# A change to a kernel

A Trainium2 kernel in raw Bass. Each change is traced through the code before it is run; then its result is given, and at the end why.

## The inputs

From the reference program:

~~~python
D_MODEL = 1024
BATCH = 1
SEQ = 1024
DEPTH = 1
RET_HEADS = 4
RET_QK_DIM = D_MODEL // RET_HEADS
RET_V_DIM = 2 * RET_QK_DIM
RET_QK_WIDTH = RET_HEADS * RET_QK_DIM
RET_V_WIDTH = RET_HEADS * RET_V_DIM
RET_CHUNK = 128
ROPE_BASE = 10000.0
LRU_WIDTH = D_MODEL
LRU_BLOCK = 256
LRU_BLOCKS = LRU_WIDTH // LRU_BLOCK
LRU_CONV = 4
LRU_C = 8.0
FFN_HIDDEN = ((8 * D_MODEL // 3 + 255) // 256) * 256
FFN_CONV = 3
NORM_EPS = 1e-6
GN_EPS = 1e-5
IN_SIZES = (RET_QK_WIDTH, RET_QK_WIDTH, RET_V_WIDTH, RET_V_WIDTH, LRU_WIDTH, LRU_WIDTH, D_MODEL, D_MODEL)
IN_WIDTH = sum(IN_SIZES)
SPLIT_POINTS = [int(v) for v in np.cumsum(IN_SIZES)[:-1]]
kernel_name = "hybrid_retention_rglru_convffn"
_drawn_inputs = setup_inputs
def setup_inputs(seed: int = 0) -> dict:
    key = jax.random.key(seed)
    ks = jax.random.split(key, 24)
    f = jnp.float32
    def nrm(k, shape, scale):
        return jax.random.normal(k, shape, f) * scale
    u = jax.random.uniform(ks[12], (DEPTH, LRU_WIDTH), f, 0.9, 0.999)
    a0 = u ** (1.0 / LRU_C)
    return {
        "x": nrm(ks[0], (BATCH, SEQ, D_MODEL), 1.0),
        "in_norm_g": 1.0 + nrm(ks[1], (DEPTH, D_MODEL), 0.02),
        "w_in": nrm(ks[2], (DEPTH, D_MODEL, IN_WIDTH), D_MODEL ** -0.5),
        "ret_gn_g": 1.0 + nrm(ks[3], (DEPTH, RET_V_WIDTH), 0.02),
        "w_ret_o": nrm(ks[4], (DEPTH, RET_V_WIDTH, D_MODEL), RET_V_WIDTH ** -0.5),
        "lru_conv_w": nrm(ks[5], (DEPTH, LRU_CONV, LRU_WIDTH), LRU_CONV ** -0.5),
        "lru_conv_b": nrm(ks[6], (DEPTH, LRU_WIDTH), 0.02),
        "lru_w_a": nrm(ks[7], (DEPTH, LRU_BLOCKS, LRU_BLOCK, LRU_BLOCK), LRU_BLOCK ** -0.5),
        "lru_b_a": nrm(ks[8], (DEPTH, LRU_BLOCKS, LRU_BLOCK), 0.02),
        "lru_w_i": nrm(ks[9], (DEPTH, LRU_BLOCKS, LRU_BLOCK, LRU_BLOCK), LRU_BLOCK ** -0.5),
        "lru_b_i": nrm(ks[10], (DEPTH, LRU_BLOCKS, LRU_BLOCK), 0.02),
        "lru_a_param": jnp.log(a0) - jnp.log1p(-a0),
        "w_rnn_o": nrm(ks[13], (DEPTH, LRU_WIDTH, D_MODEL), LRU_WIDTH ** -0.5),
        "w_out": nrm(ks[14], (DEPTH, D_MODEL, D_MODEL), D_MODEL ** -0.5),
        "ffn_norm_g": 1.0 + nrm(ks[15], (DEPTH, D_MODEL), 0.02),
        "w_up": nrm(ks[16], (DEPTH, D_MODEL, 2 * FFN_HIDDEN), D_MODEL ** -0.5),
        "ffn_conv_w": nrm(ks[17], (DEPTH, FFN_CONV, 2 * FFN_HIDDEN), FFN_CONV ** -0.5),
        "ffn_conv_b": nrm(ks[18], (DEPTH, 2 * FFN_HIDDEN), 0.02),
        "w_down": nrm(ks[19], (DEPTH, FFN_HIDDEN, D_MODEL), FFN_HIDDEN ** -0.5),
        "final_norm_g": 1.0 + nrm(ks[20], (D_MODEL,), 0.02),
    }
def setup_inputs(seed=0):
    import zlib
    import numpy as np
    out = dict(_drawn_inputs(seed))
    spreads = {}
    factors = {'in_norm_g': 3.117,
     'ret_gn_g': 8.0,
     'lru_b_a': 54.286,
     'lru_b_i': 40.632,
     'ffn_norm_g': 11.371,
     'ffn_conv_b': 11.302,
     'final_norm_g': 8.7,
     'lru_conv_b': 3.65}
    for name, (base, spread) in spreads.items():
        noise = np.random.default_rng([zlib.crc32(name.encode()), seed]).standard_normal(out[name].shape)
        drawn = base * np.exp(spread * noise) if base else spread * noise
        out[name] = __import__('jax').numpy.asarray(drawn.astype(out[name].dtype))
    for name, factor in factors.items():
        out[name] = (out[name] * factor).astype(out[name].dtype)
    return out
~~~

## The kernel

This version passes the check below. Parts that the changes do not touch are left out, as marked.

~~~python
import concourse.bass as bass
from concourse import mybir
F32 = mybir.dt.float32
F32R = mybir.dt.float32r
ALU = mybir.AluOpType
ACT = mybir.ActivationFunctionType
P = 128
D = 1024
S = 1024
KT = D // P
HALF = 512
HEADS = 4
CHUNK = 128
NCH = S // CHUNK
QK = 256
VD = 512
BC = 256
BE = KT * BC
IN_W = 10240
FFN = 2816
GROUPS = FFN // BC
LRU_BLOCKS = 4
NORM_EPS = 1e-6
GN_EPS = 1e-5
HI, LO = 0, 1
XR_PAIRS, GR_PAIRS, V_PAIRS, QK_PAIRS, G_PAIRS, M_PAIRS = (0, 2), (2, 4), (4, 8), (8, 12), (12, 16), (16, 20)
PAIR_RNNO = IN_W // BC // 2
PAIR_RETO = PAIR_RNNO + 2
PAIR_OUT = PAIR_RETO + HEADS
PAIR_FFN = PAIR_OUT + 2
COL = {XR_PAIRS: 6144, GR_PAIRS: 6144, V_PAIRS: 0, QK_PAIRS: -4096, G_PAIRS: -2048, M_PAIRS: 0}
PRM = {}
# ... lines 33 to 37 left out
PRM_W = _at
CON = {"vscale": 0, "gam": 4, "gam2": 8, "chunk": 12}
CON_W = 16
def build(nc, a):
    ds = bass.ds
    top = [nc.sbuf_base + (-nc.sbuf_base) % 64]
    def at(name, shape, dt, offset):
        n = 4
        for x in shape[1:]:
            n *= x
        assert offset + n <= nc.sbuf_top, (name, offset + n - nc.sbuf_top)
        return nc.alloc_sbuf_tensor_at(name, shape, dt, offset=offset), offset + n
    def fixed(name, shape, dt=F32):
        t, top[0] = at(name, shape, dt, top[0])
        return t
    raw = fixed("raw", [P, 2, BE])
# ... lines 54 to 62 left out
    A = top[0] + (-top[0]) % 64
    B = A + 64 * 1024
    C = B + 64 * 1024
# ... lines 66 to 107 left out
    ps = nc.alloc_psum_tensor("ps", [P, 8, HALF], F32)
    scr = nc.dram_tensor("scr", [IN_W, S], F32, kind="Internal").ap()
    scr_v = nc.dram_tensor("scr_v", [S, HEADS * VD], F32, kind="Internal").ap()
    scr_y = nc.dram_tensor("scr_y", [D, S], F32, kind="Internal").ap()
    scr_r = nc.dram_tensor("scr_r", [D, S], F32, kind="Internal").ap()
    ROW_Q, ROW_K, ROW_G, ROW_XC, ROW_GR, ROW_MR, ROW_MN = 0, 1024, 4096, 6144, 7168, 8192, 9216
# ... lines 114 to 123 left out
    sem = {n: nc.alloc_semaphore(n) for n in names}
    raw_in, w_hi, w_split, blk = ([sem[n + "0"], sem[n + "1"]] for n in ("raw", "whi", "wsp", "blk"))
    ost_ready, stored = [sem["ost0"], sem["ost1"]], [sem["sto0"], sem["sto1"]]
    def load_block(sp_, pair, slot, first, second):
        sp_.wait_ge(w_split[slot], pair + 1)
        for dst, src in (first, second):
            sp_.dma_start(dst, src).then_inc(raw_in[slot], 16)
    def load_columns(sp_, pair, slot, w, col):
        r = raw[:, slot, :].rearrange("p (k c) -> p k c", k=KT)
        v = w.rearrange("(k p) n -> p k n", p=P)
        load_block(sp_, pair, slot, *((r[:, 4 * q:4 * q + 4, :], v[:, 4 * q:4 * q + 4, ds(col, BC)]) for q in range(2)))
    def load_rows(sp_, pair, slot, w, row):
        r = raw[:, slot, :].rearrange("p (k c) -> p k c", k=2)
        load_block(sp_, pair, slot, *((r[:, k, :], w[ds(row + k * P, P), :]) for k in range(2)))
    def split_hi(act, pair, slot, n=BE):
        act.wait_ge(raw_in[slot], pair * 32 + 32)
        act.wait_ge(blk[slot], pair + 1)
        act.activation(ws[:, slot, HI, 0:n], raw[:, slot, 0:n], ACT.Copy).then_inc(w_hi[slot], 1)
    def split_lo(dve, pair, slot, n=BE):
        dve.wait_ge(w_hi[slot], pair + 1)
        dve.tensor_tensor(ws[:, slot, LO, 0:n], raw[:, slot, 0:n], ws[:, slot, HI, 0:n].bitcast(F32),
                          ALU.subtract).then_inc(w_split[slot], 1)
    def alone(eng):
        eng.sem_inc(sem["alone"], 1)
    def block_ready(pe, pair, slot):
        pe.wait_ge(w_split[slot], pair + 2)
    def split_after(f, eng, pair, slot):
        f(eng, pair, 1) if slot == 0 else f(eng, pair + 1, 0)
    def mm3(pe, out, w, x, first, last):
        pe.matmul(out, w(HI), x(HI), start=first, stop=False, skip_group_check=True)
        pe.matmul(out, w(HI), x(LO), start=False, stop=False, skip_group_check=True)
        return pe.matmul(out, w(LO), x(HI), start=False, stop=last, skip_group_check=True)
    def feature_jobs(pe, slot, src, bank0, before, done):
        w = ws[:, slot, :, :].rearrange("p a (k c) -> p a k c", k=KT)
        for job in range(4):
            half, m = job // 2, job % 2
            before(job)
            for k in range(KT):
                last = mm3(pe, ps[:, bank0 + job, :], lambda q: w[:, q, k, m * P:(m + 1) * P],
                           lambda q: src[:, q, k, half * HALF:(half + 1) * HALF], k == 0, k == KT - 1)
            last.then_inc(done if job < 3 else blk[slot], 1)
    def token_jobs(pe, slot, src, bank0, before, done):
        w = ws[:, slot, :, :].rearrange("p a (k c) -> p a k c", k=KT)
        for job in range(4):
            before(job)
            for t in (2 * job, 2 * job + 1):
                for k in range(KT):
                    last = mm3(pe, ps[:, bank0 + job, (t % 2) * BC:(t % 2 + 1) * BC],
                               lambda q: src[:, q, k, t * P:(t + 1) * P], lambda q: w[:, q, k, :],
                               k == 0, k == KT - 1)
            last.then_inc(done if job < 3 else blk[slot], 1)
    def norm_scale_act(act, src, waits, ss_sem, std_sem, out, half):
        for t in range(4 * half, 4 * half + 4):
            waits(t)
            act.activation(out(t), src[:, t, :], ACT.Square, accum_out=rms_ss[:, t:t + 1]).then_inc(ss_sem, 1)
        act.wait_ge(ss_sem, 4 * half + 4)
        cols = slice(4 * half, 4 * half + 4)
        act.activation(rms_rs[:, cols], rms_ss[:, cols], ACT.Sqrt, scale=1.0 / D,
                       bias=eps_norm[:, 0:1]).then_inc(std_sem, 1)
    def norm_apply_dve(dve, src, dst, std_sem, rs_sem, xn_sem, half):
        cols = slice(4 * half, 4 * half + 4)
        dve.wait_ge(std_sem, half + 1)
        dve.reciprocal(rms_rs[:, cols], rms_rs[:, cols]).then_inc(rs_sem, 1)
        dve.wait_ge(rs_sem, half + 1)
        for t in range(4 * half, 4 * half + 4):
            dve.tensor_scalar(dst[:, t, :], src[:, t, :], rms_rs[:, t:t + 1], None, ALU.mult).then_inc(xn_sem, 1)
    def turn_bank(n):
        return n if n < 8 else 4 + n % 4
# ... lines 192 to 202 left out
    def first_block(pe, slot_jobs, src_turn, sems):
        def before(job):
            if job == 0:
                pe.wait_ge(sems[2], 8)
            if job == 2:
                turn_pe(pe, range(8, 16), src_turn, *sems)
                pe.wait_ge(sems[2], 16)
        slot_jobs(before)
    def turn_hi(act, n, dst, g, ps_sem, hi_sem):
        half, k = n // 8, n % 8
        act.wait_ge(ps_sem, n + 1)
        act.activation(dst[:, HI, k, half * HALF:(half + 1) * HALF], ps[:, turn_bank(n), :], ACT.Copy,
                       scale=prm[:, g + k:g + k + 1]).then_inc(hi_sem, 1)
    def turn_lo(dve, n, dst, g, hi_sem, sp_sem):
        half, k = n // 8, n % 8
        cols = slice(half * HALF, (half + 1) * HALF)
        dve.wait_ge(hi_sem, n + 1)
        dve.scalar_tensor_tensor(out=dst[:, LO, k, cols], in0=ps[:, turn_bank(n), :], scalar=prm[:, g + k:g + k + 1],
                                 in1=dst[:, HI, k, cols].bitcast(F32), op0=ALU.mult, op1=ALU.subtract).then_inc(sp_sem, 1)
    eps_norm = sp[:, 6, 0:1]
    eps_gn = sp[:, 6, 1:2]
    rate = [sp[:, 3, :], sp[:, 4, :], sp[:, 5, :]]
    def reto_parts(h, j):
        if j == 0:
            return [(h - 1, 0, t) for t in (6, 7)]
        if j < 5:
            return [(h - 1, 1, 2 * (j - 1) + q) for q in range(2)]
        return [(h, 0, 2 * (j - 5) + q) for q in range(2)]
    def reto_number(hh, seg, t):
        return hh * 16 + (seg * 8 + t)
    def stage_base(lo):
        return 0 if lo == XR_PAIRS[0] else 4 * (G_PAIRS[0] - XR_PAIRS[1])
    def previous(h, j):
        return (h, j - 1) if j else (h - 1, 7)
    block = nc.Block()
    with block:
        @block.sync
        def _(sp_):
            x_t = a["x"].rearrange("b (t p) d -> p (b t) d", p=P)
            for t in range(KT):
# ... lines 243 to 247 left out
            w_in = a["w_in"][0]
            def section(pairs, lo=None):
                with sp_.Fori(pairs[0] if lo is None else lo, pairs[1]) as i:
                    for slot in range(2):
                        load_columns(sp_, i, slot, w_in, i * (2 * BC) + (slot * BC + COL[pairs]))
# ... lines 253 to 292 left out
                    for slot in range(2):
                        sp_.wait_ge(stored[slot], 16 * PAIR_RNNO)
                else:
                    sp_.wait_ge(sem["sg_used"], 4 * n)
                sp_.dma_start(stg[:, :, :], scr[ROW_MN + n * BC:ROW_MN + (n + 1) * BC, :].rearrange(
                    "(m p) s -> p m s", p=P)).then_inc(sem["sg_in"], 16)
            def load_reto(h):
                rows = a["w_ret_o"][0][ds(h * VD, VD), :].rearrange("(k p) n -> p k n", p=P)
                for slot in range(2):
                    r = raw[:, slot, :].rearrange("p (k c) -> p k c", k=4)
                    load_block(sp_, PAIR_RETO + h, slot,
                               *((r[:, 2 * q:2 * q + 2, :], rows[:, 2 * q:2 * q + 2, slot * HALF:(slot + 1) * HALF])
                                 for q in range(2)))
            for slot in range(2):
                sp_.wait_ge(blk[slot], PAIR_RNNO + 1)
            tokens = scr_v.rearrange("(c p) n -> p c n", p=P)
            def chunk_load(h, j):
                r = h * 8 + j
                slot = j % 2
                if not (isinstance(r, int) and r < 2):
                    sp_.wait_ge(sem["qsp"], r - 1)
                cols = slice(j * CHUNK, (j + 1) * CHUNK)
                for n, row in ((0, ROW_Q), (1, ROW_K)):
                    sp_.dma_start(qkv[:, slot, n * QK:(n + 1) * QK].rearrange("p (m c) -> p m c", m=2),
                                  scr[ds(h * QK + row, QK), cols].rearrange("(m p) c -> p m c", p=P)
                                  ).then_inc(sem[f"qr{slot}"], 16)
                sp_.dma_start(qkv[:, slot, 2 * QK:], tokens[:, j, ds(h * VD, VD)]).then_inc(sem[f"qr{slot}"], 16)
            def gate_load(h, j):
                r = h * 8 + j
                slot, cols = j % 2, slice(j * CHUNK, (j + 1) * CHUNK)
                if not (isinstance(r, int) and r < 2):
                    sp_.wait_ge(sem["y_done"], r - 1)
                sp_.dma_start(gch[:, slot, :, :], scr[ds(h * VD + ROW_G, VD), cols].rearrange("(m p) c -> p m c", p=P)
                              ).then_inc(sem[f"gr{slot}"], 16)
            chunk_load(0, 0)
            load_reto(0)
            for j in range(1, NCH):
                chunk_load(0, j)
                gate_load(0, j - 1)
            with sp_.Fori(1, HEADS) as h:
                for j in range(NCH):
                    chunk_load(h, j)
                    gate_load(*previous(h, j))
                    if j == 1:
                        load_reto(h)
            gate_load(HEADS - 1, 7)
            for slot in range(2):
                sp_.wait_ge(stored[slot], 16 * PAIR_RETO)
            w_o = a["w_out"][0]
            for n in range(16):
                half, t = n // 8, n % 8
# ... lines 344 to 351 left out
                if n == 5:
                    load_columns(sp_, PAIR_OUT, 1, w_o, BC)
            sp_.wait_ge(sem["acc"], 16 * HEADS)
            for t in range(0, KT, 4):
                sp_.dma_start(x1[:, t:t + 4, :], x_t[:, t:t + 4, :]).then_inc(sem["x_re"], 16)
# ... lines 357 to 380 left out
        def _(pool):
            pool.memset(sp[:, 6, 0:1], NORM_EPS).then_inc(sem["ini"], 1)
            pool.memset(sp[:, 6, 1:2], GN_EPS).then_inc(sem["ini"], 1)
            def store(pair, slot, dst):
                pool.wait_ge(ost_ready[slot], pair + 1)
                pool.dma_start(dst, ost[:, slot, :, :] if len(dst.shape) == 3 and dst.shape[1] == 2 else
                               ost[:, slot, :, :].rearrange("p m (t c) -> p (m t) c", c=BC)).then_inc(stored[slot], 16)
            def rows(pairs):
                with pool.Fori(*pairs) as i:
                    for slot in range(2):
                        store(i, slot, scr[ds(i * (2 * BC) + (slot * BC + COL[pairs]), BC), :].rearrange(
                            "(m p) s -> p m s", p=P))
# ... lines 393 to 402 left out
            rows(QK_PAIRS)
            rows(G_PAIRS)
            rows(M_PAIRS)
            for slot in range(2):
                pool.wait_ge(blk[slot], PAIR_RNNO + 1)
            pool.memset(yacc[:, :, :], 0.0).then_inc(sem["yz"], 1)
            for n in range(4):
                store(PAIR_RNNO + n // 2, n % 2, scr_r[n * BC:(n + 1) * BC, :].rearrange("(m p) s -> p m s", p=P))
            def lo_parts(h, j):
                r, slot = h * 8 + j, j % 2
                pool.wait_ge(sem["qhi"], r + 1)
                pool.tensor_tensor(qkvs[:, slot, LO, :], qkv[:, slot, :], qkvs[:, slot, HI, :].bitcast(F32),
                                   ALU.subtract).then_inc(sem["qsp"], 1)
            for j in range(NCH):
                lo_parts(0, j)
            with pool.Fori(1, HEADS) as h:
                for j in range(NCH):
                    lo_parts(h, j)
            for n in range(16):
                half, t = n // 8, n % 8
                pool.wait_ge(sem[f"mx_in{n % 4}"], 32 * (n // 4 + 1))
                pool.wait_ge(sem["acc"], 16 * (HEADS - 1) + 8 * half + t + 1)
                pool.tensor_tensor(msg[:, n % 4, :], msg[:, n % 4, :], yacc[:, t, half * HALF:(half + 1) * HALF],
                                   ALU.mult).then_inc(sem["mx_mul"], 1)
        @block.tensor
        def _(pe):
# ... lines 429 to 433 left out
            def evac_wait(pairs, i, slot):
                base = 0 if pairs in (XR_PAIRS, GR_PAIRS) else 8 * (G_PAIRS[0] - GR_PAIRS[1])
                return lambda job: pe.wait_ge(sem["evac"], i * 8 + (4 * slot + job + 1 - base))
            def section(pairs, lo=None):
                with pe.Fori(pairs[0] if lo is None else lo, pairs[1]) as i:
                    for slot in range(2):
                        block_ready(pe, i, slot)
                        feature_jobs(pe, slot, actv, 4 * slot, evac_wait(pairs, i, slot), sem["job"])
            block_ready(pe, 0, 0)
            first_block(pe, lambda before: feature_jobs(pe, 0, actv, 0, before, sem["job"]), xn_in, in_sems)
            block_ready(pe, 0, 1)
            feature_jobs(pe, 1, actv, 4, lambda job: None, sem["job"])
# ... lines 446 to 454 left out
                               sem["job"])
# ... lines 456 to 475 left out
                                                        i * 4 + (2 * slot + job // 2 + 1 - 4 * QK_PAIRS[0])), sem["job"])
# ... lines 477 to 481 left out
            for n in range(4):
                slot = n % 2
                block_ready(pe, PAIR_RNNO + n // 2, slot)
                feature_jobs(pe, slot, yr, 4 * slot,
                             lambda job: pe.wait_ge(sem["sg_used"], 4 * n - 7 + job) if n >= 2 else None, sem["job"])
            pe.wait_ge(sem["sg_used"], 16)
            def q_(slot, m):
                return lambda p: qkvs[:, slot, p, m * P:(m + 1) * P]
            def k_(slot, m):
                return lambda p: qkvs[:, slot, p, QK + m * P:QK + (m + 1) * P]
            def v_(slot):
                return lambda p: qkvs[:, slot, p, 2 * QK:]
            def scores(h, j):
                r, slot = h * 8 + j, j % 2
                pe.wait_ge(sem["qsp"], r + 1)
                if not (isinstance(r, int) and r < 2):
                    pe.wait_ge(sem["sc_mk"], r - 1)
                for m in range(2):
                    last = mm3(pe, ps[:, 0, slot * P:(slot + 1) * P], k_(slot, m), q_(slot, m), m == 0, m == 1)
                last.then_inc(sem["sc_ps"], 1)
                if not (isinstance(r, int) and r < 1):
                    pe.wait_ge(sem["km_done"], r)
                for p in range(2):
                    for m in range(2):
                        last = pe.transpose(ps[:, 1, p * QK + m * P:p * QK + (m + 1) * P],
                                            k_(slot, m)(p).bitcast(F32), ident[:, :])
                last.then_inc(sem["kt_ps"], 1)
            def outs(h, j):
                r, slot = h * 8 + j, j % 2
                pe.wait_ge(sem["sc_sp"], r + 1)
                if not (isinstance(r, int) and r < 1):
                    pe.wait_ge(sem["on_done"], r)
                last = mm3(pe, ps[:, 2, :], lambda p: scs[:, slot, p, :], v_(slot), True, j == 0)
                if j:
                    pe.wait_ge(sem["s_sp"], h * 7 + j)
                    for m in range(2):
                        last = mm3(pe, ps[:, 2, :], q_(slot, m), lambda p: sts[:, 1 - slot, p, m, :], False, m == 1)
                last.then_inc(sem["o_done"], 1)
            def update(h, j):
                r, slot = h * 8 + j, j % 2
                pe.wait_ge(sem["km_done"], r + 1)
                if not (isinstance(r, int) and r < 1):
                    pe.wait_ge(sem["t_done"], h * 7 + j)
                for m in range(2):
                    last = mm3(pe, ps[:, 3 + m, :], lambda p: ktm[:, slot, p, m * P:(m + 1) * P], v_(slot), True, True)
                last.then_inc(sem["u_ps"], 1)
            def reto(hh, seg, t):
                n = reto_number(hh, seg, t)
                slot = t // 4
                if t == 0:
                    pe.wait_ge(sem["y_sp"], hh * 8 + (4 * seg + 4))
                if t % 4 == 0 and seg == 0:
                    block_ready(pe, hh + PAIR_RETO, slot)
                if not (isinstance(n, int) and n < 2):
                    pe.wait_ge(sem["acc"], n - 1)
                w = ws[:, slot, :, :].rearrange("p a (k c) -> p a k c", k=4)
                for k in range(4):
                    last = mm3(pe, ps[:, 6 + t % 2, :], lambda p: w[:, p, k, (t % 4) * P:(t % 4 + 1) * P],
                               lambda p: yh[:, seg, p, k, :], k == 0, k == 3)
                last.then_inc(blk[slot] if seg == 1 and t % 4 == 3 else sem["reto"], 1)
            def turn_out(h, j):
                r, slot = h * 8 + j, j % 2
                pe.wait_ge(sem["on_done"], r + 1)
                if not (isinstance(r, int) and r < 1):
                    pe.wait_ge(sem["y_done"], r)
                for m in range(4):
                    last = pe.transpose(ps[:, 5, m * P:(m + 1) * P], on[:, slot, m * P:(m + 1) * P], ident[:, :])
                last.then_inc(sem["ont_ps"], 1)
            def step(h, j):
                first = isinstance(h, int)
                scores(h, j)
                if not (first and j == 0):
                    outs(*previous(h, j))
                if j < 7:
                    update(h, j)
                parts = [] if first and j < 5 else reto_parts(h, j)
                for n in parts[:1]:
                    reto(*n)
                if not (first and j == 0):
                    turn_out(*previous(h, j))
                for n in parts[1:]:
                    reto(*n)
            for j in range(NCH):
                step(0, j)
            with pe.Fori(1, HEADS) as h:
                for j in range(NCH):
                    step(h, j)
            outs(HEADS - 1, 7)
            reto(HEADS - 1, 0, 6)
            reto(HEADS - 1, 0, 7)
            turn_out(HEADS - 1, 7)
            for t in range(8):
                reto(HEADS - 1, 1, t)
            pe.wait_ge(sem["acc"], 16 * HEADS)
            for n in range(4):
                slot = n % 2
                block_ready(pe, PAIR_OUT + n // 2, slot)
                def before(job):
                    if n == 0 and job in (0, 2):
                        pe.wait_ge(sem["mx_sp"], 8 + 4 * job)
                    if n >= 2:
                        pe.wait_ge(sem["x1_done"], 4 * n - 7 + job)
                token_jobs(pe, slot, mix, 4 * slot, before, sem["job"])
            pe.wait_ge(sem["x1_done"], 16)
            ffn_sems = (sem["xn2"], sem["tr2_ps"], sem["n2_sp"])
            turn_pe(pe, range(8), xn1, *ffn_sems)
            def up(g, pair, slot, val):
                block_ready(pe, pair, slot)
                def before(job):
                    if not (isinstance(g, int) and g < 2):
                        pe.wait_ge(sem["d_add"], g * 16 + (8 + 4 * val + job + 1 - 32))
                feature_jobs(pe, slot, mix, 4 * val, before, sem["gv_job"])
# ... lines 594 to 610 left out
            def group(i, u):
                g = i * 2 + (1 + u) if not isinstance(i, int) else 2 * i + 1 + u
                c = 3 * u
                ps_ = [(i * 3 + (PAIR_FFN + 1 + (c + q) // 2), (c + q) % 2) for q in range(3)]
                up(g, *ps_[0], 0)
                up(g, *ps_[1], 1)
                down(g - 1, *ps_[2], u)
# ... lines 618 to 627 left out
        def _(act):
# ... lines 629 to 642 left out
            def job_wait(pair, slot, job):
                if job < 3:
                    act.wait_ge(sem["job"], pair * 6 + (3 * slot + job + 1))
                else:
                    act.wait_ge(blk[slot], pair + 2)
# ... lines 648 to 658 left out
            def evac_ost(i, slot, func, base):
                act.wait_ge(stored[slot], i * 16)
                for job in range(4):
                    half, m = job // 2, job % 2
                    job_wait(i, slot, job)
                    act.activation(ost[:, slot, m, half * HALF:(half + 1) * HALF], ps[:, 4 * slot + job, :],
                                   func).then_inc(sem["evac"], 1)
                act.wait_ge(sem["evac"], i * 8 + (4 * slot + 4 + 8 + base))
                act.sem_inc(ost_ready[slot], 1)
            def to_ost(lo, hi, func):
                with act.Fori(lo, hi) as i:
                    for slot in range(2):
                        split_after(split_hi, act, i, slot)
                        evac_ost(i, slot, func, 0)
# ... lines 673 to 676 left out
            def evac_v(i, slot, jobs):
                n = i - V_PAIRS[0]
                for job in jobs:
                    job_wait(i, slot, job)
                    act.activation(ost[:, slot, job // 2, (job % 2) * HALF:(job % 2 + 1) * HALF], ps[:, job, :], ACT.Copy,
                                   scale=con[:, n:n + 1]).then_inc(sem["v_evac"], 1)
                if 3 in jobs:
                    act.wait_ge(sem["v_evac"], 8 * n + 4 * slot + 4 + 4)
                    act.sem_inc(ost_ready[slot], 1)
# ... lines 686 to 736 left out
            for n in range(4):
                split_after(split_hi, act, PAIR_RNNO + n // 2, n % 2)
            def hi_parts(h, j):
                r, slot = h * 8 + j, j % 2
                act.wait_ge(sem[f"qr{slot}"], h * (48 * 4) + 48 * (j // 2 + 1))
                if not (isinstance(r, int) and r < 2):
                    act.wait_ge(sem["o_done"], r - 1)
                act.activation(qkvs[:, slot, HI, :], qkv[:, slot, :], ACT.Copy).then_inc(sem["qhi"], 1)
            def normalise(h, j):
                r, slot = h * 8 + j, j % 2
                act.wait_ge(sem["h_var"], r + 1)
                act.activation(hn[:, slot, 9:10], hn[:, slot, 8:9], ACT.Sqrt).then_inc(sem["h_std"], 1)
                if not (isinstance(r, int) and r < 2):
                    act.wait_ge(sem["ont_ps"], r - 1)
                act.wait_ge(sem["h_nb"], r + 1)
                act.activation(on[:, slot, :], ps[:, 2, :], ACT.Identity, scale=hn[:, slot, 11:12],
                               bias=hn[:, slot, 12:13]).then_inc(sem["on_done"], 1)
            def y_hi(h, j):
                r, slot = h * 8 + j, j % 2
                seg = j // 4
                act.wait_ge(sem["y_done"], r + 1)
                if j % 4 == 0 and not isinstance(h, int):
                    act.wait_ge(sem["acc"], h * 16 + (8 * seg - 8))
                if j % 4 == 0 and isinstance(h, int) and h > 0:
                    act.wait_ge(sem["acc"], h * 16 + 8 * seg - 8)
                act.activation(yh[:, seg, HI, :, (j % 4) * CHUNK:(j % 4 + 1) * CHUNK], ych[:, slot, :, :],
                               ACT.Copy).then_inc(sem["y_hi"], 1)
            def step(h, j, following):
                r, slot = h * 8 + j, j % 2
                first = isinstance(h, int)
                act.wait_ge(sem["kt_ps"], r + 1)
                act.activation(ktm[:, slot, :, :], ps[:, 1, :].rearrange("p (a c) -> p a c", a=2),
                               ACT.Copy).then_inc(sem["km_done"], 1)
                act.wait_ge(sem["sc_mk"], r + 1)
                act.activation(scs[:, slot, HI, :], sc[:, slot, :], ACT.Copy).then_inc(sem["sc_hi"], 1)
                if following:
                    hi_parts(*following)
                if not (first and j == 0):
                    normalise(*previous(h, j))
                if (j == 3 and not first) or j == 5:
                    split_hi(act, h + PAIR_RETO, 0 if j == 3 else 1)
                if j < 7:
                    act.wait_ge(sem["t_done"], h * 7 + (j + 1))
                    alone(act)
                    act.activation(sts[:, slot, HI, :, :], stt[:, :, :], ACT.Copy,
                                   scale=con[:, ds(h + CON["chunk"], 1)]).then_inc(sem["s_hi"], 1)
                if not (first and j == 0):
                    y_hi(*previous(h, j))
            hi_parts(0, 0)
            for j in range(7):
                step(0, j, (0, j + 1))
            with act.Fori(1, HEADS) as h:
                step(h - 1, 7, (h, 0))
                for j in range(7):
                    step(h, j, (h, j + 1))
            step(HEADS - 1, 7, None)
            normalise(HEADS - 1, 7)
            y_hi(HEADS - 1, 7)
            split_hi(act, PAIR_OUT, 0)
            for n in range(16):
                half, t = n // 8, n % 8
                act.wait_ge(sem["mx_f"], n + 1)
                act.activation(mix[:, HI, t, half * HALF:(half + 1) * HALF], mxf[:, n % 2, :],
                               ACT.Copy).then_inc(sem["mx_hi"], 1)
                if n == 7:
                    split_hi(act, PAIR_OUT, 1)
            for n in range(1, 4):
                split_after(split_hi, act, PAIR_OUT + n // 2, n % 2)
            for half in range(2):
                norm_scale_act(act, x1, lambda t: act.wait_ge(sem["x1_done"], 12 + t // 2 + 1), sem["ss2"], sem["std2"],
                               lambda t: xn1[:, t, :], half)
                for n in range(8 * half, 8 * half + 8):
                    turn_hi(act, n, mix, PRM["ffn_g"], sem["tr2_ps"], sem["n2_hi"])
# ... lines 810 to 820 left out
            def silu_gate(g):
                for m in range(2):
                    act.wait_ge(sem["conv_done"], g * 4 + (m + 1))
                    act.activation(gt[:, m, :], gt[:, m, :], ACT.Silu).then_inc(sem["g_silu"], 1)
            def act_hi(g, hslot):
                act.wait_ge(sem["a_mul"], g + 1)
                if not (isinstance(g, int) and g < 2):
                    act.wait_ge(sem["d_add"], g * 16 - 16)
                act.activation(hact[:, hslot, HI, :, :], vt[:, :, :], ACT.Copy).then_inc(sem["a_hi"], 1)
# ... lines 830 to 851 left out
            def row_complete(t):
                act.wait_ge(sem["d_add"], 16 * (GROUPS - 1) + 2 * t + 2)
                if t >= 2:
                    act.wait_ge(sem["ss3"], t - 1)
# ... lines 856 to 862 left out
        def _(dve):
# ... lines 864 to 875 left out
            def job_wait(pair, slot, job):
                if job < 3:
                    dve.wait_ge(sem["job"], pair * 6 + (3 * slot + job + 1))
                else:
                    dve.wait_ge(blk[slot], pair + 2)
            def stage_ready(i, slot, m, base):
                dve.wait_ge(sem["evac"], i * 8 + (4 * slot + 3 + m + 8 - base))
# ... lines 883 to 917 left out
            def small(ins):
                ins.then_inc(sem["l_st"], 1)
                spn[0] += 1
                dve.wait_ge(sem["l_st"], spn[0])
# ... lines 922 to 1003 left out
            for n in range(4):
# ... lines 1005 to 1015 left out
                dve.sem_inc(ost_ready[slot], 1)
            def stats(h, j):
                r, slot = h * 8 + j, j % 2
                dve.wait_ge(sem["o_done"], r + 1)
                dve.bn_stats(hn[:, slot, 0:6], ps[:, 2, :]).then_inc(sem["h_st"], 1)
                dve.wait_ge(sem["h_st"], r + 1)
                alone(dve)
                dve.bn_aggr(hn[:, slot, 6:8], hn[:, slot, 0:6]).then_inc(sem["h_ag"], 1)
                dve.wait_ge(sem["h_ag"], r + 1)
                dve.tensor_scalar(hn[:, slot, 8:9], hn[:, slot, 7:8], con[:, ds(h + CON["gam2"], 1)], eps_gn[:, 0:1],
                                  ALU.mult, ALU.add).then_inc(sem["h_var"], 1)
            def coefficients(h, j):
                r, slot = h * 8 + j, j % 2
                dve.wait_ge(sem["h_std"], r + 1)
                dve.reciprocal(hn[:, slot, 10:11], hn[:, slot, 9:10]).then_inc(sem["h_rec"], 1)
                dve.wait_ge(sem["h_rec"], r + 1)
                dve.tensor_scalar(hn[:, slot, 11:12], hn[:, slot, 10:11], con[:, ds(h + CON["gam"], 1)], None,
                                  ALU.mult).then_inc(sem["h_rs"], 1)
                dve.wait_ge(sem["h_rs"], r + 1)
                dve.scalar_tensor_tensor(out=hn[:, slot, 12:13], in0=hn[:, slot, 6:7], scalar=-1.0,
                                         in1=hn[:, slot, 11:12], op0=ALU.mult, op1=ALU.mult).then_inc(sem["h_nb"], 1)
            def gate(h, j):
                r, slot = h * 8 + j, j % 2
                if not (isinstance(r, int) and r < 2):
                    dve.wait_ge(sem["y_sp"], r - 1)
                dve.wait_ge(sem["ont_ps"], r + 1)
                dve.wait_ge(sem[f"gr{slot}"], h * 64 + 16 * (j // 2 + 1))
                dve.tensor_tensor(ych[:, slot, :, :], ps[:, 5, :].rearrange("p (m c) -> p m c", m=4), gch[:, slot, :, :],
                                  ALU.mult).then_inc(sem["y_done"], 1)
            def gate_lo(h, j):
                r, slot = h * 8 + j, j % 2
                seg, cols = j // 4, slice((j % 4) * CHUNK, (j % 4 + 1) * CHUNK)
                dve.wait_ge(sem["y_hi"], r + 1)
                dve.tensor_tensor(yh[:, seg, LO, :, cols], ych[:, slot, :, :], yh[:, seg, HI, :, cols].bitcast(F32),
                                  ALU.subtract).then_inc(sem["y_sp"], 1)
            def accumulate(hh, seg, t):
                if seg == 1 and t % 4 == 3:
                    dve.wait_ge(blk[t // 4], hh + (PAIR_RETO + 2))
                else:
                    dve.wait_ge(sem["reto"], hh * 14 + (8 * seg + t + 1 - (seg == 1 and t > 3)))
                cols = slice(seg * HALF, (seg + 1) * HALF)
                dve.tensor_tensor(yacc[:, t, cols], yacc[:, t, cols], ps[:, 6 + t % 2, :], ALU.add).then_inc(sem["acc"], 1)
            def step(h, j):
                r, slot = h * 8 + j, j % 2
                first = isinstance(h, int)
                before = not (first and j == 0)
                parts = [] if first and j < 5 else reto_parts(h, j)
                dve.wait_ge(sem["sc_ps"], r + 1)
                if not (first and j < 2):
                    dve.wait_ge(sem["sc_sp"], r - 1)
                dve.tensor_tensor(sc[:, slot, :], ps[:, 0, slot * P:(slot + 1) * P], mask[:, :],
                                  ALU.mult).then_inc(sem["sc_mk"], 1)
                dve.wait_ge(sem["sc_hi"], r + 1)
                dve.tensor_tensor(scs[:, slot, LO, :], sc[:, slot, :], scs[:, slot, HI, :].bitcast(F32),
                                  ALU.subtract).then_inc(sem["sc_sp"], 1)
                if before:
                    stats(*previous(h, j))
                    coefficients(*previous(h, j))
                if j < 7:
                    if not (first and j == 0):
                        dve.wait_ge(sem["s_sp"], h * 7 + j)
                    dve.wait_ge(sem["u_ps"], h * 7 + (j + 1))
                    if j:
                        for m in range(2):
                            last = dve.scalar_tensor_tensor(out=stt[:, m, :], in0=stt[:, m, :],
                                                            scalar=con[:, ds(h + CON["chunk"], 1)],
                                                            in1=ps[:, 3 + m, :], op0=ALU.mult, op1=ALU.add)
                    else:
                        last = dve.tensor_copy(stt[:, :, :], ps[:, 3:5, :])
                    last.then_inc(sem["t_done"], 1)
                for n in parts[:1]:
                    accumulate(*n)
                if (j == 3 and not first) or j == 5:
                    split_lo(dve, h + PAIR_RETO, 0 if j == 3 else 1)
                if j < 7:
                    dve.wait_ge(sem["s_hi"], h * 7 + (j + 1))
                    dve.scalar_tensor_tensor(out=sts[:, slot, LO, :, :], in0=stt[:, :, :],
                                             scalar=con[:, ds(h + CON["chunk"], 1)],
                                             in1=sts[:, slot, HI, :, :].bitcast(F32), op0=ALU.mult,
                                             op1=ALU.subtract).then_inc(sem["s_sp"], 1)
                if before:
                    gate(*previous(h, j))
                for n in parts[1:]:
                    accumulate(*n)
                if before:
                    gate_lo(*previous(h, j))
            dve.wait_ge(sem["yz"], 1)
            for j in range(NCH):
                step(0, j)
            with dve.Fori(1, HEADS) as h:
                for j in range(NCH):
                    step(h, j)
            stats(HEADS - 1, 7)
            coefficients(HEADS - 1, 7)
            accumulate(HEADS - 1, 0, 6)
            accumulate(HEADS - 1, 0, 7)
            gate(HEADS - 1, 7)
            gate_lo(HEADS - 1, 7)
            def mixed(n):
                dve.wait_ge(sem["mx_mul"], n + 1)
                if n >= 2:
                    dve.wait_ge(sem["mx_sp"], n - 1)
                dve.tensor_tensor(mxf[:, n % 2, :], msg[:, n % 4, :], mrb[:, n % 4, :], ALU.add).then_inc(sem["mx_f"], 1)
            def mixed_lo(n):
                half, t = n // 8, n % 8
                cols = slice(half * HALF, (half + 1) * HALF)
                dve.wait_ge(sem["mx_hi"], n + 1)
                dve.tensor_tensor(mix[:, LO, t, cols], mxf[:, n % 2, :], mix[:, HI, t, cols].bitcast(F32),
                                  ALU.subtract).then_inc(sem["mx_sp"], 1)
            for t in range(8):
                accumulate(HEADS - 1, 1, t)
                mixed(t)
                if t:
                    mixed_lo(t - 1)
            split_lo(dve, PAIR_OUT, 0)
            for n in range(8, 16):
                mixed(n)
                mixed_lo(n - 1)
                if n == 9:
                    split_lo(dve, PAIR_OUT, 1)
            mixed_lo(15)
            dve.wait_ge(sem["x_re"], 32)
            for n in range(4):
                pair, slot = PAIR_OUT + n // 2, n % 2
                if n:
                    split_after(split_lo, dve, pair, slot)
                for job in range(4):
                    if job < 3:
                        dve.wait_ge(sem["job"], 6 * PAIR_RETO + 3 * n + job + 1)
                    else:
                        dve.wait_ge(blk[slot], pair + 2)
                    o = x1[:, 2 * job:2 * job + 2, n * BC:(n + 1) * BC]
# ... lines 1148 to 1167 left out
            def multiply(g):
                dve.wait_ge(sem["g_silu"], g * 2 + 2)
                dve.wait_ge(sem["conv_done"], g * 4 + 4)
                dve.tensor_tensor(vt[:, :, :], vt[:, :, :], gt[:, :, :], ALU.mult).then_inc(sem["a_mul"], 1)
            def act_lo(g, hslot):
                dve.wait_ge(sem["a_hi"], g + 1)
                dve.tensor_tensor(hact[:, hslot, LO, :, :], vt[:, :, :], hact[:, hslot, HI, :, :].bitcast(F32),
                                  ALU.subtract).then_inc(sem["a_sp"], 1)
# ... lines 1176 to 1214 left out
            def finish(t):
                dve.wait_ge(sem["std3"], t + 1)
                dve.reciprocal(rms_rs[:, t:t + 1], rms_rs[:, t:t + 1]).then_inc(sem["rs3"], 1)
                dve.wait_ge(sem["rs3"], t + 1)
                dve.scalar_tensor_tensor(out=x1[:, t, :], in0=x1[:, t, :], scalar=rms_rs[:, t:t + 1], in1=gbc[:, :],
                                         op0=ALU.mult, op1=ALU.mult).then_inc(sem["out_t"], 1)
# ... lines 1221 to 1226 left out
def kernel(**inputs):
# ... lines 1228 to 1233 left out
    def dram_in(name, array):
        arrays[name] = np.ascontiguousarray(array)
        aps[name] = nc.dram_tensor(name, array.shape, F32, kind="ExternalInput").ap()
    for name in ("x", "w_in", "w_ret_o", "lru_w_a", "lru_w_i", "w_rnn_o", "w_out", "w_up", "w_down"):
        dram_in(name, get[name])
    def columns(v):
        return v.reshape(-1, P).T
    def tap_columns(w):
        taps, ch = w.shape
        return w.reshape(taps, ch // P, P).transpose(2, 1, 0).reshape(P, -1)
# ... lines 1244 to 1261 left out
    aps["out"] = nc.dram_tensor("out", (1, S, D), F32, kind="ExternalOutput").ap()
# ... lines 1263 to 1266 left out
~~~

## The check

Each version is built for the chip and then run in the instruction-level simulator with its race detector on. The run must end, and the outputs must be finite and agree with the reference within bounds. A version can fail by a data race, a semaphore race, a deadlock, NaN or inf, wrong values, a read of memory that it has not written, or a refusal by the build. The simulator fills memory that was never written with NaN and refuses most reads of bytes that still belong to an earlier tile.

## Change 1, to the kernel above

~~~diff
--- before.py
+++ after.py
@@ -232,8 +232,8 @@
         return hh * 16 + (seg * 8 + t)
     def stage_base(lo):
         return 0 if lo == XR_PAIRS[0] else 4 * (G_PAIRS[0] - XR_PAIRS[1])
-    def previous(h, j):
-        return (h, j - 1) if j else (h - 1, 7)
+    def previous(h, j, n=1):
+        return (h, j - n) if j >= n else (h - 1, j - n + NCH)
     block = nc.Block()
     with block:
         @block.sync
@@ -296,13 +296,12 @@
                     sp_.wait_ge(sem["sg_used"], 4 * n)
                 sp_.dma_start(stg[:, :, :], scr[ROW_MN + n * BC:ROW_MN + (n + 1) * BC, :].rearrange(
                     "(m p) s -> p m s", p=P)).then_inc(sem["sg_in"], 16)
-            def load_reto(h):
+            def load_reto(h, slot):
                 rows = a["w_ret_o"][0][ds(h * VD, VD), :].rearrange("(k p) n -> p k n", p=P)
-                for slot in range(2):
-                    r = raw[:, slot, :].rearrange("p (k c) -> p k c", k=4)
-                    load_block(sp_, PAIR_RETO + h, slot,
-                               *((r[:, 2 * q:2 * q + 2, :], rows[:, 2 * q:2 * q + 2, slot * HALF:(slot + 1) * HALF])
-                                 for q in range(2)))
+                r = raw[:, slot, :].rearrange("p (k c) -> p k c", k=4)
+                load_block(sp_, PAIR_RETO + h, slot,
+                           *((r[:, 2 * q:2 * q + 2, :], rows[:, 2 * q:2 * q + 2, slot * HALF:(slot + 1) * HALF])
+                             for q in range(2)))
             for slot in range(2):
                 sp_.wait_ge(blk[slot], PAIR_RNNO + 1)
             tokens = scr_v.rearrange("(c p) n -> p c n", p=P)
@@ -325,16 +324,19 @@
                 sp_.dma_start(gch[:, slot, :, :], scr[ds(h * VD + ROW_G, VD), cols].rearrange("(m p) c -> p m c", p=P)
                               ).then_inc(sem[f"gr{slot}"], 16)
             chunk_load(0, 0)
-            load_reto(0)
-            for j in range(1, NCH):
+            chunk_load(0, 1)
+            for slot in range(2):
+                load_reto(0, slot)
+            gate_load(0, 0)
+            for j in range(2, NCH):
                 chunk_load(0, j)
                 gate_load(0, j - 1)
             with sp_.Fori(1, HEADS) as h:
                 for j in range(NCH):
                     chunk_load(h, j)
                     gate_load(*previous(h, j))
-                    if j == 1:
-                        load_reto(h)
+                    if j in (1, 2):
+                        load_reto(h, j - 1)
             gate_load(HEADS - 1, 7)
             for slot in range(2):
                 sp_.wait_ge(stored[slot], 16 * PAIR_RETO)
@@ -406,8 +408,10 @@
             for slot in range(2):
                 pool.wait_ge(blk[slot], PAIR_RNNO + 1)
             pool.memset(yacc[:, :, :], 0.0).then_inc(sem["yz"], 1)
-            for n in range(4):
+            def store_rnno(n):
                 store(PAIR_RNNO + n // 2, n % 2, scr_r[n * BC:(n + 1) * BC, :].rearrange("(m p) s -> p m s", p=P))
+            for n in range(3):
+                store_rnno(n)
             def lo_parts(h, j):
                 r, slot = h * 8 + j, j % 2
                 pool.wait_ge(sem["qhi"], r + 1)
@@ -415,6 +419,8 @@
                                    ALU.subtract).then_inc(sem["qsp"], 1)
             for j in range(NCH):
                 lo_parts(0, j)
+                if j == 1:
+                    store_rnno(3)
             with pool.Fori(1, HEADS) as h:
                 for j in range(NCH):
                     lo_parts(h, j)
@@ -494,8 +500,8 @@
             def scores(h, j):
                 r, slot = h * 8 + j, j % 2
                 pe.wait_ge(sem["qsp"], r + 1)
-                if not (isinstance(r, int) and r < 2):
-                    pe.wait_ge(sem["sc_mk"], r - 1)
+                if not (isinstance(r, int) and r < 1):
+                    pe.wait_ge(sem["sc_mk"], r)
                 for m in range(2):
                     last = mm3(pe, ps[:, 0, slot * P:(slot + 1) * P], k_(slot, m), q_(slot, m), m == 0, m == 1)
                 last.then_inc(sem["sc_ps"], 1)
@@ -550,35 +556,34 @@
             def step(h, j):
                 first = isinstance(h, int)
                 scores(h, j)
+                if not (first and j < 2):
+                    turn_out(*previous(h, j, 2))
                 if not (first and j == 0):
                     outs(*previous(h, j))
                 if j < 7:
                     update(h, j)
-                parts = [] if first and j < 5 else reto_parts(h, j)
-                for n in parts[:1]:
-                    reto(*n)
-                if not (first and j == 0):
-                    turn_out(*previous(h, j))
-                for n in parts[1:]:
+                for n in [] if first and j < 5 else reto_parts(h, j):
                     reto(*n)
             for j in range(NCH):
                 step(0, j)
             with pe.Fori(1, HEADS) as h:
                 for j in range(NCH):
                     step(h, j)
+            turn_out(HEADS - 1, 6)
             outs(HEADS - 1, 7)
             reto(HEADS - 1, 0, 6)
+            turn_out(HEADS - 1, 7)
             reto(HEADS - 1, 0, 7)
-            turn_out(HEADS - 1, 7)
             for t in range(8):
                 reto(HEADS - 1, 1, t)
-            pe.wait_ge(sem["acc"], 16 * HEADS)
             for n in range(4):
                 slot = n % 2
                 block_ready(pe, PAIR_OUT + n // 2, slot)
                 def before(job):
                     if n == 0 and job in (0, 2):
                         pe.wait_ge(sem["mx_sp"], 8 + 4 * job)
+                    if n == 1 and job == 0:
+                        pe.wait_ge(sem["acc"], 16 * HEADS)
                     if n >= 2:
                         pe.wait_ge(sem["x1_done"], 4 * n - 7 + job)
                 token_jobs(pe, slot, mix, 4 * slot, before, sem["job"])
@@ -769,6 +774,8 @@
                                ACT.Copy).then_inc(sem["km_done"], 1)
                 act.wait_ge(sem["sc_mk"], r + 1)
                 act.activation(scs[:, slot, HI, :], sc[:, slot, :], ACT.Copy).then_inc(sem["sc_hi"], 1)
+                if not (first and j < 2):
+                    y_hi(*previous(h, j, 2))
                 if following:
                     hi_parts(*following)
                 if not (first and j == 0):
@@ -780,27 +787,27 @@
                     alone(act)
                     act.activation(sts[:, slot, HI, :, :], stt[:, :, :], ACT.Copy,
                                    scale=con[:, ds(h + CON["chunk"], 1)]).then_inc(sem["s_hi"], 1)
-                if not (first and j == 0):
-                    y_hi(*previous(h, j))
             hi_parts(0, 0)
+            hi_parts(0, 1)
             for j in range(7):
-                step(0, j, (0, j + 1))
+                step(0, j, (0, j + 1) if j else None)
             with act.Fori(1, HEADS) as h:
                 step(h - 1, 7, (h, 0))
                 for j in range(7):
                     step(h, j, (h, j + 1))
             step(HEADS - 1, 7, None)
+            y_hi(HEADS - 1, 6)
             normalise(HEADS - 1, 7)
-            y_hi(HEADS - 1, 7)
-            split_hi(act, PAIR_OUT, 0)
             for n in range(16):
                 half, t = n // 8, n % 8
+                if n == 1:
+                    y_hi(HEADS - 1, 7)
                 act.wait_ge(sem["mx_f"], n + 1)
                 act.activation(mix[:, HI, t, half * HALF:(half + 1) * HALF], mxf[:, n % 2, :],
                                ACT.Copy).then_inc(sem["mx_hi"], 1)
-                if n == 7:
-                    split_hi(act, PAIR_OUT, 1)
-            for n in range(1, 4):
+                if n == 5:
+                    split_hi(act, PAIR_OUT, 0)
+            for n in range(4):
                 split_after(split_hi, act, PAIR_OUT + n // 2, n % 2)
             for half in range(2):
                 norm_scale_act(act, x1, lambda t: act.wait_ge(sem["x1_done"], 12 + t // 2 + 1), sem["ss2"], sem["std2"],
@@ -1058,18 +1065,22 @@
             def step(h, j):
                 r, slot = h * 8 + j, j % 2
                 first = isinstance(h, int)
-                before = not (first and j == 0)
                 parts = [] if first and j < 5 else reto_parts(h, j)
                 dve.wait_ge(sem["sc_ps"], r + 1)
                 if not (first and j < 2):
                     dve.wait_ge(sem["sc_sp"], r - 1)
                 dve.tensor_tensor(sc[:, slot, :], ps[:, 0, slot * P:(slot + 1) * P], mask[:, :],
                                   ALU.mult).then_inc(sem["sc_mk"], 1)
+                if not (first and j < 2):
+                    gate(*previous(h, j, 2))
                 dve.wait_ge(sem["sc_hi"], r + 1)
                 dve.tensor_tensor(scs[:, slot, LO, :], sc[:, slot, :], scs[:, slot, HI, :].bitcast(F32),
                                   ALU.subtract).then_inc(sem["sc_sp"], 1)
-                if before:
+                if not (first and j == 0):
                     stats(*previous(h, j))
+                if not (first and j < 2):
+                    gate_lo(*previous(h, j, 2))
+                if not (first and j == 0):
                     coefficients(*previous(h, j))
                 if j < 7:
                     if not (first and j == 0):
@@ -1093,24 +1104,14 @@
                                              scalar=con[:, ds(h + CON["chunk"], 1)],
                                              in1=sts[:, slot, HI, :, :].bitcast(F32), op0=ALU.mult,
                                              op1=ALU.subtract).then_inc(sem["s_sp"], 1)
-                if before:
-                    gate(*previous(h, j))
                 for n in parts[1:]:
                     accumulate(*n)
-                if before:
-                    gate_lo(*previous(h, j))
             dve.wait_ge(sem["yz"], 1)
             for j in range(NCH):
                 step(0, j)
             with dve.Fori(1, HEADS) as h:
                 for j in range(NCH):
                     step(h, j)
-            stats(HEADS - 1, 7)
-            coefficients(HEADS - 1, 7)
-            accumulate(HEADS - 1, 0, 6)
-            accumulate(HEADS - 1, 0, 7)
-            gate(HEADS - 1, 7)
-            gate_lo(HEADS - 1, 7)
             def mixed(n):
                 dve.wait_ge(sem["mx_mul"], n + 1)
                 if n >= 2:
@@ -1122,23 +1123,31 @@
                 dve.wait_ge(sem["mx_hi"], n + 1)
                 dve.tensor_tensor(mix[:, LO, t, cols], mxf[:, n % 2, :], mix[:, HI, t, cols].bitcast(F32),
                                   ALU.subtract).then_inc(sem["mx_sp"], 1)
+            gate(HEADS - 1, 6)
+            stats(HEADS - 1, 7)
+            gate_lo(HEADS - 1, 6)
+            coefficients(HEADS - 1, 7)
+            mixed(0)
+            accumulate(HEADS - 1, 0, 6)
+            gate(HEADS - 1, 7)
+            mixed(1)
+            mixed_lo(0)
+            gate_lo(HEADS - 1, 7)
+            accumulate(HEADS - 1, 0, 7)
             for t in range(8):
                 accumulate(HEADS - 1, 1, t)
-                mixed(t)
-                if t:
-                    mixed_lo(t - 1)
-            split_lo(dve, PAIR_OUT, 0)
-            for n in range(8, 16):
+                mixed(t + 2)
+                mixed_lo(t + 1)
+                if t == 4:
+                    split_lo(dve, PAIR_OUT, 0)
+            for n in range(10, 16):
                 mixed(n)
                 mixed_lo(n - 1)
-                if n == 9:
-                    split_lo(dve, PAIR_OUT, 1)
             mixed_lo(15)
             dve.wait_ge(sem["x_re"], 32)
             for n in range(4):
                 pair, slot = PAIR_OUT + n // 2, n % 2
-                if n:
-                    split_after(split_lo, dve, pair, slot)
+                split_after(split_lo, dve, pair, slot)
                 for job in range(4):
                     if job < 3:
                         dve.wait_ge(sem["job"], 6 * PAIR_RETO + 3 * n + job + 1)
~~~

### Trace

1. Hunks in order.
- `previous` gains a lag `n`.
- `load_reto` takes one slot (`raw`, `raw_in`, `w_split`).
- Sync issues `chunk_load(0, 1)` before both reto loads. In the loop, the reto loads fall at j=1 (slot 0) and j=2 (slot 1).
- Pool issues `store_rnno(3)` after `lo_parts(0, 1)`.
- PE: `scores` waits `sc_mk >= r` (bank 0). `turn_out` (bank 5) moves to lag 2, directly after `scores`. The tail is reordered, and the `acc` 64 wait moves from before output block 0 to block 1.
- ACT: `y_hi` moves to lag 2, `hi_parts(0, 1)` comes early, and the PAIR_OUT splits move.
- DVE: `gate` and `gate_lo` move to lag 2. `mixed(0)` and `mixed(1)` run before the last gates, and the splits move.

2. Indices. `previous(h, 0, 2)` gives (h-1, 6), `previous(h, 1, 2)` gives (h-1, 7) and `previous(h, 2, 2)` gives (h, 0). With n=1, j=0 gives (h-1, 7), as before. In ACT's Fori, `step(h - 1, 7, ...)` reaches (h-1, 5). Chunks 0 to 29 are covered in the steps and 30 and 31 in each tail, once on every engine.

3. Startup on sync. `chunk_load(0, 1)` has r=1, so no wait, and writes `qkv` slot 1. It now precedes the `w_split` waits of `load_reto`. Does slot 1 overlay something alive? Slot 0 of the same tensor is already loaded at that point behind the same `blk` waits. The layout lines are left out, so overlap at slot 1 alone cannot be examined. The reto loads still wait `w_split[slot] >= PAIR_RETO + 1`, and ACT's split of (PAIR_RETO, 0) finds its load issued.

4. Startup on ACT and Pool. `hi_parts(0, 1)` waits `qr1 >= 48`; `lo_parts(0, 1)` waits `qhi >= 2`; both can be met before any PE attention step. `store_rnno(3)` then waits `ost_ready[1]`, which DVE raises without needing Pool's later work. `step(0, 0, None)` and `step(0, 1, (0, 2))` keep one `hi_parts` per chunk. `hi_parts(0, 2)` waits `o_done >= 1`, supplied by `outs(0, 0)` in PE step 1, which needs only `sc_sp >= 1` from DVE step 0.

5. Middle trip, r=10 (h=1, j=2): is there a cycle?
- PE: `scores` needs qsp 11, sc_mk 10 and km_done 10. `turn_out(8)` needs on_done 9 (ACT step 9) and y_done 8 (`gate(7)`, DVE step 9). `outs(9)` needs sc_sp 10, on_done 9 and s_sp 8.
- DVE: mask product; `gate(8)` needs ont_ps 9, y_sp 7 and its gate load; then sc_hi 11; `stats(9)` needs o_done 10; `gate_lo(8)` needs y_hi 9.
- ACT: kt_ps 11, sc_mk 11, `y_hi(8)` needs y_done 9, `hi_parts(11)` needs o_done 10, `normalise(9)` needs h_var 10.
ACT's `sc_hi` precedes `y_hi`, so DVE obtains `sc_hi` freely, and DVE's gate precedes its `sc_hi` wait, so ACT obtains `y_done`. `coefficients(9)` waits for `h_std`, raised after `y_hi(8)` and `hi_parts`. There is no loop.

6. Gate loads. Sync's order is chunk r, gate r-1, chunk r+1. `gate_load(9)` waits y_done 8, reached in DVE step 9, before chunk 11 is needed in ACT step 10. `gate_load(10)` waits y_done 9, so two loads never share one `gr` semaphore while `gate` of the earlier one still waits. The skill's warning about two DMAs filling one count is therefore satisfied.

7. Double buffers under the longer lag.
- `on`: `normalise(9)` overwrites slot 1 after ont_ps 8, meaning `turn_out(7)` completed; chunk 8 sits in slot 0.
- `ych`: `gate(8)` waits y_sp 7, which includes both readers of chunk 6.
- Bank 5: `turn_out(8)` waits y_done 8, so the reader of chunk 7 is finished.
- `scs` and `ktm`: kt_ps follows the earlier `outs` and `update` on PE, and the Trainium skill's TensorE page says matmuls complete in program order.
- `sts`: `update` still follows `outs`, and `t_done` needs `u_ps`.

8. `yh` and reto. `reto(h, 0, 0)` at j=5 waits y_sp 8h+4. `gate_lo(h, 3)` occurs in DVE step 5, before its accumulate. `reto(h-1, 1, 0)` at j=1 waits 8h, from `gate_lo(h-1, 7)` in DVE step (h, 1). Reuse: `y_hi(h, 0)` in ACT step 2 waits acc 16h-8, reached in step 0. `y_hi(h, 4)` in step 6 waits acc 16h, reached in step 4. Both are earlier than their waits.

9. Could grouped retos block? The second of a pair with number n+1 waits acc n, meaning number n-1, finished in DVE's prior step. Weight splits: slot 0 at j=3 needs `blk[0]` from `reto(h-1, 1, 3)` at j=2; slot 1 at j=5 needs `reto(h-1, 1, 7)` at j=4. Loads at j=1 and j=2 precede both. Bank 0 gains protection from `sc_mk >= r`, since PE no longer writes while the previous mask product reads.

10. Tail, last trips. DVE `gate(3, 6)` takes ont_ps 31 from PE's first tail call. `stats(3, 7)` takes o_done 32. ACT does `y_hi(3, 6)`, then `normalise(3, 7)`. `mixed(0)` needs mx_mul 1; Pool asks acc 49, met in DVE step (3, 5). ACT n=0 gives mx_hi 1. `accumulate(3, 0, 6)` needs reto 49, and PE issues it before `turn_out(3, 7)`. `gate(3, 7)` needs ont_ps 32. ACT at n=1 runs `y_hi(3, 7)` on y_done 32; its wait for mx_f 2 comes after. `mixed_lo(0)` and `gate_lo(3, 7)` are then satisfied. `reto(3, 0, 7)` needs acc 54, already present.

11. DVE loop: t=0 does `mixed(2)` and `mixed_lo(1)`; t=6 does `mixed(8)`, where Pool asks acc 57, given at t=0; t=7 does `mixed(9)` and asks 58. Then 10 to 15. All 16 are covered. `split_lo(PAIR_OUT, 0)` at t=4 follows `mixed_lo(5)`; ACT splits after n=5, its `blk[0]` having come with `reto(3, 1, 3)`. The refill lines for `msg` are left out.

12. Is `mix` or `mxf` now written over a live buffer? `mixed(0)` follows `stats(3, 7)`, so `qkvs`, `scs` and `sts` have no later reader. `on`, `ych`, `gch` slot 1 and `hn` are still live, where formerly `mixed(0)` came after them. The offsets are left out; no printed line shows or excludes overlap.

13. Output projection. Block 0 uses banks 0 to 3. Job 0 waits mx_sp 8, job 2 waits 16; tokens 0 to 3 lie in half 0. Bank 2's last readers, `stats` and `normalise(3, 7)`, precede `turn_out(3, 7)` through on_done 32. Banks 6 and 7 are first touched by block 1, behind acc 64, and bank 5's gate precedes that too. Splits: n=0 on both ACT and DVE now handles (PAIR_OUT, 1), n=1 handles (PAIR_OUT+1, 0), so the counts match and PE block 1 is fed.

14. Weighing. No printed wait fails, and no deadlock or bank clash was found. The riskiest new access is the early `mix`/`mxf` write beside live `on`, `ych` and `gch`. It is closed only in part, by `stats(HEADS - 1, 7)` preceding `mixed(0)`; the placement is unseen. The next is block 0's bank use, closed by `mx_sp` 8. The forecast is a pass, with a race through overlay as the remaining danger.

Verdict before the run: it passes the check (chance of passing: 77 in 100).

### Result

The version passed the check.

## Why change 1 passed

A near version failed with a data race:

~~~text
PsumBankConflict: PSUM bank conflict (core 0): PE WRITE(ps) and the earlier DVE READ(ps) both use PSUM bank 0, partitions 0-31, and nothing orders them: the earlier instruction is DVE instruction #312 and engine PE is only synchronized with DVE instructions through #311.
Prior Instruction I-9054 : DVE TensorTensor wait:S[sc_ps]>=1 out=[dt.float32@sc_85_set:[[256, 128], [1, 128]]] in=[dt.float32@ps_set:[[4096, 128], [1, 128]], dt.float32@mask_54_set:[[128, 128], [1, 128]]] op=AluOpType.mult  update:S[sc_mk]++1
[cut]
~~~

From that version to this one:

~~~diff
--- before.py
+++ after.py
@@ -501,6 +501,6 @@
                 r, slot = h * 8 + j, j % 2
                 pe.wait_ge(sem["qsp"], r + 1)
-                if not (isinstance(r, int) and r < 2):
-                    pe.wait_ge(sem["sc_mk"], r - 1)
+                if not (isinstance(r, int) and r < 1):
+                    pe.wait_ge(sem["sc_mk"], r)
                 for m in range(2):
                     last = mm3(pe, ps[:, 0, slot * P:(slot + 1) * P], k_(slot, m), q_(slot, m), m == 0, m == 1)
@@ -808,5 +808,5 @@
                 if n == 5:
                     split_hi(act, PAIR_OUT, 0)
-            for n in range(1, 4):
+            for n in range(4):
                 split_after(split_hi, act, PAIR_OUT + n // 2, n % 2)
             for half in range(2):
@@ -1148,6 +1148,5 @@
             for n in range(4):
                 pair, slot = PAIR_OUT + n // 2, n % 2
-                if n:
-                    split_after(split_lo, dve, pair, slot)
+                split_after(split_lo, dve, pair, slot)
                 for job in range(4):
                     if job < 3:
~~~

The easiest place to break was bank 0 between `scores(0, 0)` and `scores(0, 1)`. Both chunks use `ps[:, 0, slot * P:(slot + 1) * P]`: different columns, one bank.

In the passing kernel `hi_parts(0, 1)` ran inside ACT's `step(0, 0, ...)`, after `act.wait_ge(sem["sc_mk"], r + 1)`. PE's wait for `qsp` 2 therefore implied that DVE's first mask product was done. The change issues `hi_parts(0, 1)` before any step, so `qsp` 2 no longer implies that.

The near version exempted r < 2 from the `sc_mk` wait, so `scores(0, 1)` had nothing else ordering it. Its message names DVE TensorTensor I-9054, with `wait:S[sc_ps]>=1`, reading `ps` and updating `sc_mk`: the chunk 0 product. The PE write is likely the first matmul of `scores(0, 1)`, since the message does not print that instruction.

Here `if not (isinstance(r, int) and r < 1)` with `pe.wait_ge(sem["sc_mk"], r)` makes r=1 wait for `sc_mk` 1. Later chunks were already ordered, because `hi_parts` of chunk r follows ACT's wait for `sc_mk` r. The rule is in the message and on the Trainium skill's PSUM page: two engines on one bank and quadrant must be ordered, disjoint columns included. By that page the near version's race would be a real collision if the two accesses overlapped in time; not run on a chip.

The trace in hindsight. The forecast was right. Step 9 decided it, but only in one sentence and with a wrong account: "Bank 0 gains protection". Nothing was gained over the passing kernel, whose every chunk was ordered through ACT's `sc_mk` wait, `qhi` and `qsp`. The early `hi_parts(0, 1)` removes that order for r=1 alone, and the new wait restores it. Step 4 saw that both waits "can be met before any PE attention step" but did not carry this to bank 0, and step 14 ranked other risks first. Step 1 is wrong in one point of order: only `mixed(0)` runs before both last gate calls, while `mixed(1)` follows `gate(HEADS - 1, 7)` and precedes only `gate_lo(HEADS - 1, 7)`; step 10 does not rest on that. The other recounted numbers hold. Steps 3 and 12 rested on left-out layout, and step 11 on left-out refill lines. The pass settles these doubts for the simulated run only.

To carry over. When a conversion is hoisted ahead of a wait that preceded it on its engine, list the consumers that relied on that wait through its semaphore chain. Check that each, including first trips exempted by an `r < 2` guard, still has a wait ordering its use of the PSUM bank.
